# A change to a kernel

A Trainium2 kernel in raw Bass. Each change is traced through the code before it is run; then its result is given, and at the end why.

## The inputs

From the reference program:

~~~python
D_MODEL = 1024
BATCH = 1
SEQ = 512
DEPTH = 2
GRID_W = 64
CTX_LEN = 256
N_MIXERS = 3
RMS_EPS = 1e-6
CONV_WIDTH = 3
HGRN_HEADS = 8
HGRN_HEAD_DIM = D_MODEL // HGRN_HEADS
HGRN_CHUNK = 32
S5_GROUP = 16
S5_GROUPS = D_MODEL // S5_GROUP
S5_STATE = 64
S5_MIN_STEP = 1e-3
S5_MAX_STEP = 1e-1
S5_CLIP = 1e-4
PEER_HEADS = 8
PEER_NKEYS = 128
PEER_EXPERTS = PEER_NKEYS * PEER_NKEYS
PEER_QDIM = 256
PEER_HALF = PEER_QDIM // 2
PEER_TOPK = 16
PEER_BLOCK = 128
PEER_V_SCALE = 0.5
kernel_name = 'hybrid_conv_hgrn2_s5_peer_dit'
_drawn_inputs = setup_inputs
def setup_inputs(seed: int = 0) -> dict:
    key = jax.random.key(seed)
    ks = iter(jax.random.split(key, 40))
    nrm = lambda shape, scale: scale * jax.random.normal(next(ks), shape, jnp.float32)
    n_a, n_b, n_c = (_n_layers_of(kk) for kk in range(N_MIXERS))
    D = D_MODEL
    inv = D ** -0.5
    G, P, GC = S5_GROUPS, S5_STATE, S5_GROUP
    lam_im0 = math.pi * jnp.arange(P, dtype=jnp.float32)
    return {
        'x': nrm((BATCH, SEQ, D), 1.0),
        'c': nrm((BATCH, D), 1.0),
        'ctx': nrm((BATCH, CTX_LEN, D), 1.0),
        'c_ctx': nrm((D,), 1.0),
        'ada_w': nrm((DEPTH, D, 6 * D), 0.5 * inv),
        'ada_b': nrm((DEPTH, 6 * D), 0.02),
        'norm1_g': 1.0 + nrm((DEPTH, D), 0.02),
        'norm2_g': 1.0 + nrm((DEPTH, D), 0.02),
        'conv_w_in': nrm((n_a, D, 3 * D), inv),
        'conv_k': nrm((n_a, CONV_WIDTH, D), CONV_WIDTH ** -0.5),
        'conv_w_out': nrm((n_a, D, D), inv),
        'hgrn_w_in': nrm((n_b, D, 5 * D), inv),
        'hgrn_lb': nrm((DEPTH, 2, D), 0.1),
        'hgrn_norm_g': 1.0 + nrm((n_b, D), 0.02),
        'hgrn_w_out': nrm((n_b, D, D), inv),
        's5_lambda_re': -0.5 + nrm((n_c, 2, G, P), 0.01),
        's5_lambda_im': lam_im0 + nrm((n_c, 2, G, P), 0.01),
        's5_log_step': jax.random.uniform(next(ks), (n_c, 2, G), jnp.float32, math.log(S5_MIN_STEP), math.log(S5_MAX_STEP)),
        's5_b_re': nrm((n_c, G, P, GC), (2 * GC) ** -0.5),
        's5_b_im': nrm((n_c, G, P, GC), (2 * GC) ** -0.5),
        's5_c_re': nrm((n_c, 2, G, GC, P), (2 * P) ** -0.5),
        's5_c_im': nrm((n_c, 2, G, GC, P), (2 * P) ** -0.5),
        's5_d': nrm((n_c, D), 1.0),
        's5_w_glu': nrm((n_c, D, 2 * D), inv),
        'peer_w_q': nrm((DEPTH, D, PEER_HEADS * PEER_QDIM), inv),
        'peer_keys': nrm((DEPTH, PEER_HEADS, 2, PEER_NKEYS, PEER_HALF), PEER_HALF ** -0.5),
        'peer_u': nrm((DEPTH, PEER_EXPERTS, D), inv),
        'peer_v': nrm((DEPTH, PEER_EXPERTS, D), PEER_V_SCALE),
        'final_g': 1.0 + nrm((D,), 0.02),
    }
def setup_inputs(seed=0):
    import zlib
    import numpy as np
    out = dict(_drawn_inputs(seed))
    spreads = {}
    factors = {'ctx': 8.0,
     'c_ctx': 8.0,
     'norm1_g': 2.881,
     'norm2_g': 26.456,
     'hgrn_lb': 8.0,
     'hgrn_norm_g': 42.514,
     'final_g': 2.717}
    for name, (base, spread) in spreads.items():
        noise = np.random.default_rng([zlib.crc32(name.encode()), seed]).standard_normal(out[name].shape)
        drawn = base * np.exp(spread * noise) if base else spread * noise
        out[name] = __import__('jax').numpy.asarray(drawn.astype(out[name].dtype))
    for name, factor in factors.items():
        out[name] = (out[name] * factor).astype(out[name].dtype)
    return out
~~~

## The kernel

This version passes the check below. Parts that the changes do not touch are left out, as marked.

~~~python
from contextlib import ExitStack
import concourse.bass as bass
from concourse import mybir
from concourse.alu_op_type import AluOpType as ALU
ACT = mybir.ActivationFunctionType
# ... lines 6 to 11 stand in the diff
KC = D // P
SEQ, CTX = 512, 256
TOK = SEQ + CTX
GRID_W = 64
HEADS = 8
TOPK = 16
NKEYS = 128
LISTS = 2 * HEADS
CHUNK = 32
XCH = SEQ // CHUNK
CCH = CTX // CHUNK
NCH = XCH + CCH
EPS = 1e-6
LOWEST = -3.0e38
RAW = 4
SPLIT = 2
STAGE_T = 32
# ... lines 29 to 38 stand in the diff
class Trunk:
    def __init__(self, nc, ctx, a):
        self.nc, self.a = nc, a
        def sb(name, shape, dt=F32):
            return ctx.enter_context(nc.sbuf_tensor(name, shape, dt))
        def sem(name):
            return ctx.enter_context(nc.semaphore(name))
# ... lines 46 to 51 left out
        self.raw = sb("w_raw", [P, RAW, D])
        self.w_hi = sb("w_hi", [P, SPLIT, D], F32R)
        self.w_lo = sb("w_lo", [P, SPLIT, D], F32R)
        self.ident = sb("ident", [P, P])
        self.ones = sb("ones", [P, P])
        self.iota = sb("iota", [P, P])
# ... lines 58 to 62 left out
        self.psum = ctx.enter_context(nc.psum_tensor("psum", [P, 8, 512], F32))
        self.raw_in = [sem(f"raw_in{i}") for i in range(RAW)]
        self.raw_at = [0] * RAW
        self.rows_in = [sem(f"rows_in{i}") for i in range(max(UBUF, *VBUF))]
        self.rows_at = [0] * len(self.rows_in)
        self.hi_done = sem("w_hi_done")
        self.lo_done = sem("w_lo_done")
        self.tile_done = sem("tile_product_done")
        self.acc_free = [sem(f"acc_free{x}") for x in range(2)]
        self.settled = sem("settled")
        self.tiles = 0
    def sem(self, name):
        self.own.append(self.own_ctx.enter_context(self.nc.semaphore(name)))
        return self.own[-1]
    def retire(self):
        with self.nc.Block() as block:
            @block.gpsimd
            def _(pool):
                for s in self.own:
                    pool.sem_clear(s)
        self.own = []
        self.own_ctx.close()
    def settle(self, eng):
        eng.sem_inc(self.settled, 1)
    def load(self, sp, src, i, slot, n_raw, turn):
        sp.wait_ge(self.lo_done, i + (self.tiles + RAW - n_raw + 1))
        sp.dma_start(self.raw[:, slot, :], src).then_inc(self.raw_in[slot], 16)
    def hi(self, act, i, slot, s, turn):
        act.wait_ge(self.raw_in[slot], turn * 16 + (self.raw_at[slot] + 16))
        act.wait_ge(self.tile_done, i + (self.tiles + 1))
        act.activation(self.w_hi[:, s, :], self.raw[:, slot, :], ACT.Copy).then_inc(self.hi_done, 1)
    def lo(self, pool, i, slot, s):
        pool.wait_ge(self.hi_done, i + (self.tiles + 1))
        pool.tensor_tensor(self.w_lo[:, s, :], self.raw[:, slot, :], self.w_hi[:, s, :].bitcast(F32),
                           ALU.subtract).then_inc(self.lo_done, 1)
    def context_h(self, scope, tag):
        self.hc_hi = scope.enter_context(self.nc.sbuf_tensor("hc_hi" + tag, [P, KC, CTX], F32R))
        self.hc_lo = scope.enter_context(self.nc.sbuf_tensor("hc_lo" + tag, [P, KC, CTX], F32R))
    def moving(self, tokens):
        x = [(self.h_hi[:, :, 0:min(tokens, SEQ)], self.h_lo[:, :, 0:min(tokens, SEQ)])]
        return x + ([(self.hc_hi[:], self.hc_lo[:])] if tokens == TOK else [])
    def product(self, pe, i, s, moving, ks=range(KC)):
        if ks[0] == 0:
            pe.wait_ge(self.lo_done, i + (self.tiles + RAW + 1))
            pe.wait_ge(self.acc_free[s], i // 2 + (self.tiles // 2 + 1))
        for k in ks:
            wh = self.w_hi[:, s, k * P:(k + 1) * P]
            wl = self.w_lo[:, s, k * P:(k + 1) * P]
            for n, (hi, lo) in enumerate(moving):
                out = self.psum[:, 2 * s + n, 0:hi.shape[2]]
                pe.matmul(out, wh, hi[:, k], start=(k == 0), stop=False)
                pe.matmul(out, wh, lo[:, k], start=False, stop=False)
                last = pe.matmul(out, wl, hi[:, k], start=False, stop=(k == KC - 1))
        if ks[-1] == KC - 1:
            last.then_inc(self.tile_done, 1)
    def wait_product(self, eng, i):
        eng.wait_ge(self.tile_done, i + (self.tiles + SPLIT + 1))
    def acc(self, s, tokens):
        return self.psum[:, 2 * s:2 * s + 2, :].rearrange("p b n -> p (b n)")[:, 0:tokens]
    def count_rows(self, n, slots):
        for x in range(slots):
            self.rows_at[x] += 16 * len(range(x, n, slots))
    def end_stage(self, n, n_raw):
        self.tiles += n
        for s in range(n_raw):
            self.raw_at[s] += 16 * n // n_raw
def norm_scales(t, dve, layer, done):
    for n in range(2):
        at = 24 * n + KC
        dve.scalar_tensor_tensor(out=t.gs[:, layer, n], in0=t.mod[:, layer, :, at:at + KC], scalar=1.0,
                                 in1=t.gains[:, 2 * n + layer].unsqueeze(1).to_broadcast([P, 2, KC]),
                                 op0=ALU.add, op1=ALU.mult).then_inc(done, 1)
def stage_setup(t):
    nc, a = t.nc, t.a
    with ExitStack() as ctx:
        sb = lambda n, s, d=F32: ctx.enter_context(nc.sbuf_tensor(n, s, d))
# ... lines 139 to 145 left out
        row = sb("mod_row", [2, 6 * D])
        aw = sb("ada_w", [P, 3, KC, 512])
        small_in, x_in = t.sem("small_in"), t.sem("x_in")
        aw_in = [t.sem(f"ada_in{i}") for i in range(3)]
        const_done, id_zero = t.sem("const_done"), t.sem("id_zero")
        silu_done, row_mm, row_out = t.sem("silu_done"), t.sem("row_mm"), t.sem("row_out")
        flipped, mod_done, lb_step, lb_exp = t.sem("flipped"), t.sem("mod_done"), t.sem("lb_step"), t.sem("lb_exp")
        N = 6 * D // 512
        with nc.Block() as block:
            @block.sync
            def _(sp):
# ... lines 157 to 160 left out
                with sp.Fori(0, N // 3) as q:
                    for s in range(3):
                        sp.wait_ge(row_mm, q * 3 + (s + 1))
                        sp.dma_start(aw[:, s], a["ada_w"][bass.ds(q * 3 + s, 1)].rearrange(
# ... lines 165 to 169 left out
            def _(pool):
                pool.memset(t.ident[:], 0.0).then_inc(id_zero, 1)
# ... lines 172 to 180 left out
            def _(act):
# ... lines 182 to 185 left out
                with act.Fori(0, N // 2) as q:
                    for s in range(2):
                        act.wait_ge(row_mm, q * 2 + (3 + s + 1))
                        act.activation(row[:, bass.ds(q * 1024 + s * 512, 512)], t.psum[0:2, s, :],
                                       ACT.Copy).then_inc(row_out, 1)
            @block.tensor
            def _(pe):
                pe.sem_inc(row_mm, 3)
                pe.sem_inc(row_out, 2)
                pe.sem_inc(t.lo_done, RAW)
                pe.sem_inc(t.tile_done, SPLIT)
# ... lines 197 to 239 left out
def stage_norm(t, layer, n, tokens):
# ... lines 241 to 245 left out
    with ExitStack() as ctx:
        sb = lambda nm, s, d=F32: ctx.enter_context(nc.sbuf_tensor(nm + tag, s, d))
# ... lines 248 to 254 left out
        xn_done, hi_done, lo_done = (t.sem(s + tag) for s in ("xn_", "hi_", "lo_"))
        stored = t.sem("stored" + tag) if final else None
        h_hi, h_lo = (t.h_hi, t.hc_hi), (t.h_lo, t.hc_lo)
        shift = lambda k, c: t.mod[:, layer, c, 24 * n + k:24 * n + k + 1]
        with nc.Block() as block:
            @block.scalar
            def _(act):
# ... lines 262 to 266 left out
                act.activation(rs[:], t.acc(0, tokens), ACT.Sqrt, bias=t.eps[:],
                               scale=1.0 / D).then_inc(root, 1)
# ... lines 269 to 326 left out
def stage_conv(t, y_hi, y_lo):
    nc = t.nc
    T = TOK
    n = 3 * KC
    BODY = 12
    ADA_SLOTS = 6
    ADA = 48 * BODY // n
    with ExitStack() as ctx:
        sb = lambda nm, s, d=F32: ctx.enter_context(nc.sbuf_tensor(nm, s, d))
# ... lines 336 to 342 left out
        product = sb("ada_product", [P, D])
        dots = sb("ada_dots", [P, 2, ADA])
# ... lines 345 to 351 left out
        with nc.Block() as block:
# ... lines 353 to 399 left out
            def _(dve):
# ... lines 401 to 405 left out
                def ada(q, j):
# ... lines 407 to 409 left out
                    row = aw[:, j % ADA_SLOTS]
# ... lines 411 to 505 left out
def stage_rank(t, layer, tokens, top, top_i, h_tok):
    nc = t.nc
    blocks = tokens // P
    n, BODY = LISTS, 4
    tag = f"r{layer}"
    with ExitStack() as ctx:
        sb = lambda nm, s, d=F32: ctx.enter_context(nc.sbuf_tensor(nm + tag, s, d))
# ... lines 513 to 519 left out
        S = SPARSE[layer]
# ... lines 521 to 524 left out
        with nc.Block() as block:
# ... lines 526 to 538 left out
            def _(pe):
                pe.wait_ge(k_in, 16)
                def turn_h(pe):
# ... lines 542 to 568 left out
            def _(act):
                act.sem_inc(s_done, 1)
                act.sem_inc(taken, 2)
                def query(c, i):
                    t.wait_product(act, c)
                    act.wait_ge(s_mm, c + 1)
                    act.activation(qT[:, i % 2], t.acc(i % SPLIT, tokens),
                                   ACT.Copy).then_inc(q_done, 1)
                    act.wait_ge(q_done, c + 1)
                    act.sem_inc(t.acc_free[i % SPLIT], 1)
                def score(c, i):
# ... lines 580 to 586 left out
                    act.wait_ge(s_cp, (c + 1) * ((blocks + 3) // 4))
                    act.sem_inc(s_done, 1)
                act.sem_inc(s_mm, 2)
                for i in range(SPLIT):
                    t.hi(act, i, i % RAW, i % SPLIT, 0)
                for s in range(S):
                    act.wait_ge(h_turned, s + 1)
                    act.activation(h_tok[:, s], t.psum[:, 6:8, :].rearrange("p b n -> p (b n)"),
                                   ACT.Copy).then_inc(h_tok_done, 1)
# ... lines 596 to 607 left out
            def _(dve):
                for s in range(S):
                    t0 = tokens - (S - s) * P
                    hi, lo = (t.hc_hi, t.hc_lo) if t0 >= SEQ else (t.h_hi, t.h_lo)
                    at = slice(t0 % SEQ, t0 % SEQ + P)
                    dve.tensor_tensor(h_sum[:, s], hi[:, :, at].bitcast(F32), lo[:, :, at].bitcast(F32),
                                      ALU.add).then_inc(h_sum_done, 1)
                with dve.Fori(0, n // BODY) as q:
                    for i in range(BODY):
# ... lines 617 to 620 left out
                        for b in range(blocks):
                            dve.max(t8[:, s, b, 0], sc[:, s, b]).then_inc(rank, 1)
                        dve.wait_ge(rank, c * (5 * blocks) + blocks)
                        t.settle(dve)
                        for b in range(blocks):
                            dve.max_index(i8[:, s, b, 0], t8[:, s, b, 0], sc[:, s, b]).then_inc(rank, 1)
                        dve.wait_ge(rank, c * (5 * blocks) + 2 * blocks)
                        t.settle(dve)
                        for b in range(blocks):
                            dve.match_replace(sc[:, s, b], t8[:, s, b, 0], sc[:, s, b], LOWEST).then_inc(rank, 1)
                        dve.wait_ge(rank, c * (5 * blocks) + 3 * blocks)
                        t.settle(dve)
                        for b in range(blocks):
                            dve.max(t8[:, s, b, 1], sc[:, s, b]).then_inc(rank, 1)
                        dve.wait_ge(rank, c * (5 * blocks) + 4 * blocks)
                        t.settle(dve)
                        for b in range(blocks):
                            dve.max_index(i8[:, s, b, 1], t8[:, s, b, 1], sc[:, s, b]).then_inc(rank, 1)
                        dve.wait_ge(rank, c * (5 * blocks) + 5 * blocks)
                        dst = lambda x: x[:, :, bass.ds(c, 1), :].rearrange("p b a k -> p b (a k)")
                        dve.tensor_copy(dst(top), t8[:, s].rearrange("p b a k -> p b (a k)")).then_inc(taken_v, 1)
                        dve.tensor_copy(dst(top_i), i8[:, s].rearrange("p b a k -> p b (a k)")).then_inc(taken_v, 1)
                        dve.wait_ge(taken_v, c * 2 + 2)
                        dve.sem_inc(taken, 1)
        t.end_stage(n, RAW)
def stage_gates(t, layer, tokens, top, top_i, h_tok, idx, weight, g_dram, act_dram):
    nc = t.nc
    S = SPARSE[layer]
# ... lines 649 to 726 stand in the diff
                    between()
                    flat = lambda h: cand[:, h].rearrange("p a b -> p (a b)")
                    for part in range(2):
                        o = 8 * part
                        t.settle(dve)
                        for h in range(HEADS):
                            last = dve.max(best[:, h, o:o + 8], flat(h))
                        step(last)
                        between()
                        t.settle(dve)
                        for h in range(HEADS):
                            last = dve.max_index(pos[:, h, o:o + 8], best[:, h, o:o + 8], flat(h))
                        step(last)
                        between()
                        if part == 0:
                            t.settle(dve)
                            for h in range(HEADS):
                                last = dve.match_replace(flat(h), best[:, h, 0:8], flat(h), LOWEST)
                            step(last)
                            between()
                    pf = pos[:].rearrange("p h k -> p (h k)")
                    dve.tensor_single_scalar(half_u[:, 0], pf, 4, ALU.logical_shift_right)
                    step(dve.tensor_single_scalar(half_u[:, 1], pf, 15, ALU.bitwise_and))
                    dve.tensor_copy(topf[:], top_i[:, b])
                    step(dve.tensor_copy(half[:], half_u[:]))
# ... lines 752 to 757 stand in the diff
                            bc(t.iota[:, 0:K].unsqueeze(1).unsqueeze(1), [P, HEADS, K, K]), ALU.is_equal))
                        between()
                        step(dve.tensor_tensor(pick[:], pick[:], bc(tf[:, :, c, :].unsqueeze(2), [P, HEADS, K, K]),
                                               ALU.mult))
# ... lines 762 to 854 stand in the diff
                    act.sem_inc(stored[x], 16)
                    act.sem_inc(spilled[x], 16)
                def ahead(c):
                    t.wait_product(act, c)
                    if c + SPLIT < NKEYS:
                        t.hi(act, c + SPLIT, (c + SPLIT) % RAW, c % SPLIT, (c + SPLIT) // RAW)
                    act.wait_ge(spilled[c % 2], 16 * (c // 2 + 1))
# ... lines 862 to 867 stand in the diff
                        act.wait_ge(stored[s % 2], 16 * (s // 2 + 1))
                    act.wait_ge(g_mm, g + 1)
                    act.activation(stage[:, s % 2, :, 4 * x:4 * x + 4],
                                   t.psum[:, 4 + g % 2, :].rearrange("p (t j) -> p j t", j=NKEYS),
                                   ACT.Copy).then_inc(g_cp, 1)
# ... lines 873 to 921 stand in the diff
                    sp.wait_ge(stored[x], 16 * (n // 2 + 1))
        t.count_rows(dots, UBUF)
        t.end_stage(NKEYS, RAW)
def stage_experts(t, layer, tokens, idx, weight, g_dram, act_dram):
    nc = t.nc
    S = SPARSE[layer]
    Td = tokens - S * P
    NB = VBUF[layer]
    tag = f"e{layer}"
    n = NKEYS
    last_q = n // QUAD - 1
    A = 4
    with ExitStack() as ctx:
        sb = lambda nm, s, d=F32: ctx.enter_context(nc.sbuf_tensor(nm + tag, s, d))
        gt = sb("gt", [P, 2, QUAD * Td])
        act_f = sb("act_f", [P, A, Td])
# ... lines 938 to 941 left out
        g_in = t.sem("g_in" + tag)
        act_in = [t.sem(f"act_in{x}{tag}") for x in range(A)]
        v_in, v_at = t.rows_in, list(t.rows_at)
        gated, ahi_done, alo_done = (t.sem(x + tag) for x in ("gated", "ahi_done", "alo_done"))
        v_used, sum_zero, turned, out_done = (t.sem(x + tag) for x in ("v_used", "sum_zero", "turned", "out_done"))
        with nc.Block() as block:
            @block.sync
            def _(sp):
                def act_load(c, x):
                    sp.wait_ge(alo_done, c + 1)
                    sp.dma_start(act_f[:, x], act_dram[bass.ds(c, 1)].rearrange("a p x -> p (a x)")).then_inc(
                        act_in[x], 16)
                def quad_load(q):
                    sp.wait_ge(gated, q * QUAD + 1)
                    sp.dma_start(gt[:, bass.ds(q % 2, 1), :].rearrange("p a x -> p (a x)"),
                                 g_dram[bass.ds(q, 1)].rearrange("a i n x -> i (a n x)")).then_inc(g_in, 16)
                def quad(q, more):
                    for i in range(QUAD):
                        c = q * QUAD + i
# ... lines 961 to 968 left out
                sp.sem_inc(alo_done, A)
                sp.sem_inc(gated, QUAD + 1)
# ... lines 971 to 977 left out
            def _(pool):
                rows = t.a[f"peer_v{layer}"].rearrange("j i d -> (j i) d")
                pool.memset(acc[:], 0.0).then_inc(sum_zero, 1)
                for d in range(S * n):
                    if d >= NB:
                        pool.wait_ge(v_used, S + d - NB + 1)
                    pool.indirect_dma_start(
                        out=vbuf[:, d % NB], out_offset=None, in_=rows,
                        in_offset=bass.IndirectOffsetOnAxis(ap=idx[:, d % S, d // S:d // S + 1], axis=0)).then_inc(
                            v_in[d % NB], 16)
            @block.tensor
            def _(pe):
                def quad(q, begin, end):
                    for i in range(QUAD):
                        c, s = q * QUAD + i, i % 2
                        pe.wait_ge(alo_done, c + (A + 1))
                        pe.wait_ge(t.lo_done, c + (t.tiles + RAW + 1))
# ... lines 995 to 1033 left out
            def _(dve):
                def gate(q, c, i, x):
# ... lines 1036 to 1041 left out
                def low(c, x):
                    dve.wait_ge(ahi_done, c + 1)
                    dve.tensor_tensor(a_lo[:, x % 2], act_f[:, x], a_hi[:, x % 2].bitcast(F32),
                                      ALU.subtract).then_inc(alo_done, 1)
                def add_row(q, c, i, s):
                    slot = (i * S + s) % NB
                    turn = 16 * (QUAD * S // NB)
# ... lines 1049 to 1089 left out
def stage_hgrn(t, y):
# ... lines 1091 to 1102 left out
    with ExitStack() as ctx:
        sb = lambda nm, s, d=F32: ctx.enter_context(nc.sbuf_tensor(nm, s, d))
# ... lines 1105 to 1124 left out
        S = {x: t.sem("h_" + x) for x in names}
# ... lines 1126 to 1136 left out
        with nc.Block() as block:
# ... lines 1138 to 1144 left out
            def _(pool):
# ... lines 1146 to 1167 left out
                def lo(q, j):
                    t.lo(pool, q * BODY + j, j % N_RAW, j % SPLIT)
                def turn(q, u, more):
                    if more:
                        for i in range(PER if more == 1 else PER - SPLIT):
                            lo(q, PER * (u + 1) + SPLIT + i)
# ... lines 1174 to 1177 left out
            def _(pe):
# ... lines 1179 to 1231 left out
                def turn(q, u, more):
                    h = q * 2 + u
                    nxt = lambda i: tile(q, u + 1, i) if more else None
                    nxt(0)
                    to_tokens(h, 0)
                    nxt(1)
                    for d in range(2):
                        to_tokens(h, d + 1)
                        scores(h, d)
                    if more:
                        at = (q, u + 1)
                        tile(*at, 2, range(KC // 2))
                        steps = [(i, k) for i in range(2, 5) for k in range(KC)][KC // 2:-KC // 2]
                        parts = [steps[x * len(steps) // 5:(x + 1) * len(steps) // 5] for x in range(5)]
                        key_values(h, [[(at + (i,), [k]) for i, k in part] for part in parts])
                    else:
                        key_values(h, None)
                    output(h)
                    if more:
                        tile(*at, 4, range(KC // 2, KC))
                    pe.wait_ge(S["osq"], h + 1)
                    pe.matmul(bank(2), t.ones[:], osq, start=True, stop=True).then_inc(S["osum"], 1)
# ... lines 1254 to 1260 left out
            def _(act):
                def hi(q, j):
                    t.hi(act, q * BODY + j, j % N_RAW, j % SPLIT, q * (BODY // N_RAW) + j // N_RAW)
                def evac(q, u, i, more=1):
# ... lines 1265 to 1267 left out
                    T = TOK if i < 3 else SEQ
# ... lines 1269 to 1287 left out
                def turn(q, u, more):
                    h = q * 2 + u
                    nxt = lambda i: evac(q, u + 1, i, more) if more else None
                    for d in range(2):
                        act.wait_ge(S["b_done"], h * 2 + (d + 1))
                        act.wait_ge(S["d2"], h * 2 + (d + 1))
                        act.activation(e[d][:], e[d][:], ACT.Exp).then_inc(S["d2_exp"], 1)
                        act.wait_ge(S["d1"], h * 2 + (d + 1))
                        act.activation(km[d][:], qm[d][:], ACT.Exp, scale=-1.0).then_inc(S["d1_exp"], 1)
                        act.wait_ge(S["d1_exp"], h * 4 + (2 * d + 1))
                        act.activation(qm[d][:], qm[d][:], ACT.Exp).then_inc(S["d1_exp"], 1)
                    for d in range(2):
                        act.activation(qd[d][:], b[d][:, 0:SEQ], ACT.Exp).then_inc(S["b_exp"], 1)
                        act.activation(dc[d][:].unsqueeze(2), av(b[d])[:, :, LAST[d]:LAST[d] + 1],
                                       ACT.Exp).then_inc(S["dc_done"], 1)
                    nxt(0)
                    copy_tokens(h, 0)
                    nxt(1)
                    copy_tokens(h, 1)
                    copy_tokens(h, 2)
                    if more:
                        logs(h + 1)
                    nxt(2)
                    act.wait_ge(S["qd_done"], h * 2 + 2)
                    nxt(3)
                    act.wait_ge(S["o_mm"], h + 1)
                    act.activation(o, t.psum[:, 7], ACT.Copy).then_inc(S["o_cp"], 1)
                    act.wait_ge(S["o_cp"], h + 2)
                    act.activation(osq, o, ACT.Square).then_inc(S["osq"], 1)
                    nxt(4)
                    act.wait_ge(S["osum"], h + 1)
                    act.activation(orn, t.psum[:, 6], ACT.Sqrt, bias=t.eps[:], scale=1.0 / P).then_inc(S["oroot"], 1)
# ... lines 1320 to 1327 left out
            def _(dve):
# ... lines 1329 to 1342 left out
                def turn(q, u, more):
# ... lines 1344 to 1359 left out
                    for r in range(ROWS):
                        rows = slice(r * CHUNK, (r + 1) * CHUNK)
# ... lines 1362 to 1377 left out
                    at = 0
# ... lines 1379 to 1411 left out
def stage_split(t, y):
    nc = t.nc
    hi_done, lo_done = t.sem("y_hi_done"), t.sem("y_lo_done")
# ... lines 1415 to 1426 left out
def hybrid_trunk(nc, a):
    with ExitStack() as ctx:
        t = Trunk(nc, ctx, a)
        dense = [T - S * P for T, S in zip((TOK, SEQ), SPARSE)]
        g_dram = [nc.dram_tensor(f"gates{i}", [GROUPS, P, T // STAGE_T, QUAD * STAGE_T], F32, kind="Internal").ap()
                  for i, T in enumerate(dense)]
        act_dram = [nc.dram_tensor(f"acts{i}", [NKEYS, P, T], F32, kind="Internal").ap() for i, T in enumerate(dense)]
        stage_setup(t)
        for layer, tokens in enumerate((TOK, SEQ)):
# ... lines 1436 to 1449 left out
            with ExitStack() as pick:
                S = SPARSE[layer]
                sb = lambda n, s, d=F32: pick.enter_context(nc.sbuf_tensor(f"{n}{layer}", s, d))
                idx, weight = sb("expert_idx", [P, S, P], U32), sb("expert_weight", [P, S, P])
                with ExitStack() as lists:
                    sb = lambda n, s, d=F32: lists.enter_context(nc.sbuf_tensor(f"{n}{layer}", s, d))
                    h_tok = sb("h_tok", [P, S, D])
# ... lines 1457 to 1467 left out
def kernel(**inputs):
# ... lines 1469 to 1475 left out
    def tiles(w):
# ... lines 1477 to 1514 left out
~~~

## The check

Each version is built for the chip and then run in the instruction-level simulator with its race detector on. The run must end, and the outputs must be finite and agree with the reference within bounds. A version can fail by a data race, a semaphore race, a deadlock, NaN or inf, wrong values, a read of memory that it has not written, or a refusal by the build. The simulator fills memory that was never written with NaN and refuses most reads of bytes that still belong to an earlier tile.

## Change 1, to the kernel above

~~~diff
--- before.py
+++ after.py
@@ -6,6 +6,7 @@
 AX = mybir.AxisListType
 F32 = mybir.dt.float32
 F32R = mybir.dt.float32r
+BF16 = mybir.dt.bfloat16
 U32 = mybir.dt.uint32
 P = 128
 D = 1024
@@ -29,10 +30,8 @@
 QUAD = 4
 GROUPS = NKEYS // QUAD
 SPARSE = (2, 1)
-LEAD = (16, 8)
-PRE = (12, 16)
-OH_BODY = ((2, 4), (6, 8))
-UBUF = 6
+LEAD = (16, 20)
+UBUF = 5
 VBUF = (8, 4)
 def banks(tokens):
     return [(t0, min(512, tokens - t0)) for t0 in range(0, tokens, 512)]
@@ -649,78 +648,117 @@
     blocks = tokens // P
     dense = blocks - S
     Td = dense * P
-    lead, pre = LEAD[layer], PRE[layer]
+    lead = LEAD[layer]
     per = (NKEYS - lead) // dense
-    body, groups = OH_BODY[layer]
-    gap = body * KC // groups
-    rounds = (per - pre) // body
     GB = P // 4
-    assert lead + dense * per == NKEYS and pre + rounds * body == per and rounds * groups == GB
+    gap = per * KC // GB
+    assert lead + dense * per == NKEYS and per * KC == gap * GB
     tag = f"g{layer}"
     K = TOPK
     STAGES, STAGE_G = P // STAGE_T, STAGE_T // 4
+    EQ, OJ = 3, 2
     dots = S * P
     moving = t.moving(Td)
     with ExitStack() as ctx:
         sb = lambda nm, s, d=F32: ctx.enter_context(nc.sbuf_tensor(nm + tag, s, d))
         cand = sb("cand", [P, HEADS, K, K])
-        pick = sb("pick", [P, HEADS, K, K])
+        pick = cand
         best = sb("best", [P, HEADS, K])
         pos = sb("pos", [P, HEADS, K], U32)
         half_u = sb("half_u", [P, 2, HEADS * K], U32)
         half = sb("half", [P, 2, HEADS * K])
         topf = sb("topf", [P, LISTS, K])
-        sel = sb("sel", [P, 3, HEADS * K])
+        sel = sb("sel", [P, 4, HEADS * K])
         ex = sb("ex", [P, HEADS, K])
         den = sb("den", [P, HEADS])
-        selT = sb("selT", [P, 3, P])
-        oi = sb("oi", [P, 8, P])
-        oj = sb("oj", [P, 8, P])
+        gate_T = sb("gate_T", [P, 2, 2, P])
+        eq_i = sb("eq_i", [P, EQ, 4, P], F32R)
+        eq_j = sb("eq_j", [P, EQ, 4, P], BF16)
+        oj = sb("oj", [P, OJ, 2, 4, P], F32R)
         stage = sb("stage", [P, 2, NKEYS, STAGE_T])
         act_f = sb("act_g", [P, 2, Td])
         ubuf = sb("u_rows", [P, UBUF, D])
         pre_act = sb("pre_act", [P, S, P])
+        h_row = t.psum[:, 1:4:2, :]
         gelu_done = t.sem("gelu_done" + tag)
         spilled = [t.sem(f"spilled{x}{tag}") for x in range(2)]
-        dv, ex_in, ex_done = (t.sem(x + tag) for x in ("dv", "ex_in", "ex_done"))
-        sel_T, selT_cp, oh_ready, g_mm, g_cp = (t.sem(x + tag) for x in ("sel_T", "selT_cp", "oh_ready", "g_mm", "g_cp"))
+        dv, ex_in, ex_done, h_ready = (t.sem(x + tag) for x in ("dv", "ex_in", "ex_done", "h_ready"))
+        sel_ready, sel_T, oh_ready, oj_ready = (t.sem(x + tag) for x in ("sel_ready", "sel_T", "oh_ready", "oj_ready"))
+        g_mm, g_cp = (t.sem(x + tag) for x in ("g_mm", "g_cp"))
         stored = [t.sem(f"stored{x}{tag}") for x in range(2)]
         idx_done, u_used, pre_gelu = (t.sem(x + tag) for x in ("idx_done", "u_used", "pre_gelu"))
         u_in, u_at = t.rows_in, list(t.rows_at)
-        DV = 1 + 5 + 2 + 1 + 2 * 3 + 3 + 1
-        def first(b):
-            return lead + b * per
-        def groups_in(c):
-            r = (c - lead) % per - pre
-            if c < lead or r < 0:
-                return []
-            b, at = (c - lead) // per, r // body * groups
-            return [b * GB + at + x for x in range(groups) if (x * gap + gap // 2) // KC == r % body]
+        END = NKEYS * KC
+        def start(b):
+            return (lead + b * per) * KC
+        def at(g):
+            return start(g // GB) + g % GB * gap + gap // 2
+        group_at = {at(g): g for g in range(dense * GB)}
+        turn_at = {start(b) - 12: b for b in range(dense)}
+        order = [(lead * KC // 2, True, 0), (lead * KC - 14, False, 0)]
+        for b in range(1, max(dense, S)):
+            order += [(start(b - 1) + per * KC // 3 * 2 // (2 if b < dense else 1), True, b)] if b < S else []
+            order += [(start(b) - 16, False, b)] if b < dense else []
+        def dots_by(p):
+            p0 = lead * KC // 2 + 16
+            return max(0, min(dots, dots * (p - p0) // (END - 16 - p0)))
+        turn_h = [next(p for p in range(END) if dots_by(p) >= P * s) for s in range(1, S)]
+        def on_pool(c):
+            return c < lead or c % 2
         with nc.Block() as block:
             @block.vector
             def _(dve):
                 bc = lambda ap, shape: ap.to_broadcast(shape)
-                steps, low, dotted = [0], [0], [0]
+                steps, here, dotted, turned = [0], [0], [0], [0]
                 def step(ins):
                     steps[0] += 1
                     ins.then_inc(dv, 1)
                     dve.wait_ge(dv, steps[0])
-                def lows(upto):
-                    while low[0] < min(upto, NKEYS):
-                        c = low[0]
+                def low(c):
+                    if c < NKEYS and not on_pool(c):
+                        dve.wait_ge(t.lo_done, c + (t.tiles + RAW))
                         t.lo(dve, c, c % RAW, c % SPLIT)
-                        low[0] += 1
                 def dots_to(upto):
-                    while dotted[0] < min(upto, dots):
+                    while dotted[0] < upto:
                         d = dotted[0]
                         s, r = d // P, d % P
+                        if r == 0:
+                            dve.wait_ge(h_ready, s + 1)
                         dve.wait_ge(u_in[d % UBUF], u_at[d % UBUF] + 16 * (d // UBUF + 1))
-                        row = ubuf[:, d % UBUF]
-                        dve.scalar_tensor_tensor(out=row, in0=row, scalar=1.0, in1=h_tok[:, s], op0=ALU.mult,
+                        row = ubuf[:, d % UBUF].rearrange("p (b n) -> p b n", b=2)
+                        dve.scalar_tensor_tensor(out=row, in0=row, scalar=1.0, in1=h_row, op0=ALU.mult,
                                                  op1=ALU.mult,
                                                  accum_out=pre_act[:, s, r:r + 1]).then_inc(u_used, 1)
                         dotted[0] += 1
-                def select(b, between):
+                def sel_in(b):
+                    dve.wait_ge(sel_T, b + 1)
+                    if b >= 2:
+                        dve.wait_ge(oj_ready, (b - 1) * GB)
+                    step(dve.tensor_copy(gate_T[:, b % 2].rearrange("p c x -> p (c x)"),
+                                         t.psum[:, 6 + b % 2, 2 * P:4 * P]))
+                def one_hots(g):
+                    b, r = g // GB, g % GB * 4
+                    if g % GB == 0:
+                        sel_in(b)
+                    if g >= EQ:
+                        dve.wait_ge(g_mm, g - EQ + 1)
+                        dve.wait_ge(oj_ready, g - EQ + 1)
+                    for c, eq in ((0, eq_i), (1, eq_j)):
+                        x = t.psum[:, 6 + b % 2, c * P + r:c * P + r + 4]
+                        last = dve.tensor_tensor(eq[:, g % EQ], bc(t.iota[:].unsqueeze(1), [P, 4, P]),
+                                                 bc(x.unsqueeze(2), [P, 4, P]), ALU.is_equal)
+                    last.then_inc(oh_ready, 1)
+                def advance(upto):
+                    while here[0] < min(upto, END):
+                        p = here[0]
+                        if p % KC == 0:
+                            low(p // KC + 1)
+                        if p + 14 in group_at:
+                            one_hots(group_at[p + 14])
+                        if p % 2:
+                            dots_to(dots_by(p))
+                        here[0] += 1
+                def select(b, sparse, between):
                     tb = top[:, b].rearrange("p (h c) k -> p h c k", c=2)
                     step(dve.tensor_tensor(cand[:], bc(tb[:, :, 0, :].unsqueeze(3), [P, HEADS, K, K]),
                                            bc(tb[:, :, 1, :].unsqueeze(2), [P, HEADS, K, K]), ALU.add))
@@ -752,6 +790,8 @@
                     step(dve.tensor_tensor(ex[:], best[:], bc(best[:, :, 0:1], [P, HEADS, K]), ALU.subtract))
                     dve.sem_inc(ex_in, 1)
                     tf = topf[:].rearrange("p (h c) k -> p h c k", c=2)
+                    if turned[0]:
+                        dve.wait_ge(sel_T, turned[0])
                     for c in range(2):
                         step(dve.tensor_tensor(
                             pick[:], bc(half[:, c].rearrange("p (h k) -> p h k", k=K).unsqueeze(3), [P, HEADS, K, K]),
@@ -762,93 +802,60 @@
                         between()
                         step(dve.tensor_reduce(sel[:, c].rearrange("p (h k) -> p h k", k=K), pick[:], AX.X, ALU.add))
                         between()
-                    dve.wait_ge(ex_done, (b + S) % blocks + 1)
+                    return sparse
+                for n, (end, sparse, b) in enumerate(order):
+                    begin, calls = here[0], [0]
+                    def between():
+                        calls[0] += 1
+                        advance(begin + (end - begin) * calls[0] // 13)
+                    select(dense + b if sparse else b, sparse, between)
+                    dve.wait_ge(ex_done, n + 1)
                     step(dve.tensor_reduce(den[:], ex[:], AX.X, ALU.add))
                     step(dve.reciprocal(den[:], den[:]))
-                    gate = sel[:, 2] if b < dense else weight[:, b - dense]
+                    gate = weight[:, b] if sparse else ex[:].rearrange("p h k -> p (h k)")
                     step(dve.tensor_tensor(gate.rearrange("p (h k) -> p h k", k=K), ex[:],
                                            bc(den[:].unsqueeze(2), [P, HEADS, K]), ALU.mult))
-                def one_hots(g):
-                    b, r0 = g // GB, g % GB * 4
-                    if g >= 2:
-                        dve.wait_ge(g_mm, g - 1)
-                    for r in range(r0, r0 + 4):
-                        col = lambda c: selT[:, c, r:r + 1]
-                        dve.tensor_scalar(oi[:, r % 8], t.iota[:], col(0), None, ALU.is_equal)
-                        last = dve.tensor_scalar(oj[:, r % 8], t.iota[:], col(1), col(2), ALU.is_equal, ALU.mult)
-                    last.then_inc(oh_ready, 1)
-                lows(1)
-                for s in range(S):
-                    end = lead * (s + 1) // S
-                    begin, calls = lead * s // S, [0]
-                    def between():
-                        calls[0] += 1
-                        lows(2 + begin + (end - begin) * calls[0] // 12)
-                    select(dense + s, between)
-                    step(dve.scalar_tensor_tensor(out=idx[:, s], in0=sel[:, 1], scalar=float(NKEYS), in1=sel[:, 0],
-                                                  op0=ALU.mult, op1=ALU.add))
-                    dve.sem_inc(idx_done, 1)
-                    lows(2 + end - 1)
-                early = dots // dense * pre // per // 2
-                for b in range(dense):
-                    d0, d1 = dots * b // dense, dots * (b + 1) // dense
-                    calls = [0]
-                    def between():
-                        calls[0] += 1
-                        lows(first(b) + 1 + pre * calls[0] // 13)
-                        dots_to(d0 + early * calls[0] // 12)
-                    select(b, between)
-                    lows(first(b) + pre)
-                    dve.wait_ge(sel_T, b + 1)
-                    if b:
-                        dve.wait_ge(g_mm, b * GB)
-                    step(dve.tensor_copy(selT[:], t.psum[:, 6, 0:3 * P].rearrange("p (c x) -> p c x", x=P)))
-                    dve.sem_inc(selT_cp, 1)
-                    d2, n = d0 + early, per - pre
-                    lows(first(b) + pre + 1)
-                    for x in range(n):
-                        c = first(b) + pre + x
-                        mine = groups_in(c)
-                        for y, g in enumerate(mine):
-                            one_hots(g)
-                            dots_to(d2 + ((d1 - d2) * (2 * x + y)) // (2 * n))
-                        lows(c + 2)
-                        dots_to(d2 + (d1 - d2) * (x + 1) // n)
-                    dots_to(d1)
-                lows(NKEYS)
+                    if sparse:
+                        step(dve.scalar_tensor_tensor(out=idx[:, b], in0=sel[:, 1], scalar=float(NKEYS),
+                                                      in1=sel[:, 0], op0=ALU.mult, op1=ALU.add))
+                        dve.sem_inc(idx_done, 1)
+                    else:
+                        step(dve.tensor_copy(sel[:, 2].bitcast(F32R), gate))
+                        step(dve.tensor_tensor(sel[:, 3].bitcast(F32R), gate, sel[:, 2], ALU.subtract))
+                        dve.sem_inc(sel_ready, 1)
+                        turned[0] += 1
+                    advance(end)
+                advance(END)
+                dots_to(dots)
                 for s in range(S):
                     dve.wait_ge(pre_gelu, s + 1)
                     step(dve.tensor_tensor(weight[:, s], weight[:, s], pre_act[:, s], ALU.mult))
             @block.tensor
             def _(pe):
-                pe.sem_inc(g_cp, 2)
-                pe.sem_inc(selT_cp, 1)
-                up = lambda c, s, ks=range(KC): t.product(pe, c, s, moving, ks)
-                with pe.Fori(0, lead // 2) as q:
-                    for i in range(2):
-                        up(q * 2 + i, i)
-                with pe.Fori(0, dense) as b:
-                    with pe.Fori(0, pre // 2) as q:
-                        for i in range(2):
-                            up(b * per + q * 2 + (lead + i), i)
-                    pe.wait_ge(dv, b * (DV) + (S * DV + DV - 1))
-                    pe.wait_ge(selT_cp, b + 1)
-                    for c in range(3):
-                        last = pe.transpose(t.psum[:, 6, c * P:(c + 1) * P], sel[:, c], t.ident[:])
+                def turn(b):
+                    pe.wait_ge(sel_ready, b + 1)
+                    if b >= 2:
+                        pe.wait_ge(oh_ready, (b - 1) * GB)
+                    for c in range(4):
+                        last = pe.transpose(t.psum[:, 6 + b % 2, c * P:(c + 1) * P], sel[:, c], t.ident[:])
                     last.then_inc(sel_T, 1)
-                    with pe.Fori(0, rounds) as r:
-                        for i in range(body):
-                            for k in range(KC):
-                                if (i * KC + k) % gap == gap // 2:
-                                    x = (i * KC + k) // gap
-                                    u = x % 2
-                                    pe.wait_ge(oh_ready, b * GB + r * groups + (x + 1))
-                                    pe.wait_ge(g_cp, b * GB + r * groups + (x + 1))
-                                    for j in range(4):
-                                        last = pe.matmul(t.psum[:, 4 + u, j * P:(j + 1) * P], oi[:, 4 * u + j],
-                                                         oj[:, 4 * u + j], start=True, stop=True)
-                                    last.then_inc(g_mm, 1)
-                                up(b * per + r * body + (lead + pre + i), i % 2, [k])
+                def group(g):
+                    pe.wait_ge(oj_ready, g + 1)
+                    if g >= 2:
+                        pe.wait_ge(g_cp, g - 1)
+                    for j in range(4):
+                        for x in range(2):
+                            last = pe.matmul(t.psum[:, 4 + g % 2, j * P:(j + 1) * P], eq_i[:, g % EQ, j],
+                                             oj[:, g % OJ, x, j], start=(x == 0), stop=(x == 1))
+                    last.then_inc(g_mm, 1)
+                for c in range(NKEYS):
+                    for k in range(KC):
+                        p = c * KC + k
+                        if p in turn_at:
+                            turn(turn_at[p])
+                        if p in group_at:
+                            group(group_at[p])
+                        t.product(pe, c, c % SPLIT, moving, [k])
             @block.scalar
             def _(act):
                 for x in range(2):
@@ -862,6 +869,16 @@
                     act.activation(act_f[:, c % 2], t.acc(c % SPLIT, Td), ACT.Gelu).then_inc(gelu_done, 1)
                     act.wait_ge(gelu_done, c + 1)
                     act.sem_inc(t.acc_free[c % SPLIT], 1)
+                def scale_group(g):
+                    act.wait_ge(oh_ready, g + 1)
+                    if g >= OJ:
+                        act.wait_ge(g_mm, g - OJ + 1)
+                    b, r = g // GB, g % GB * 4
+                    for j in range(4):
+                        for x in range(2):
+                            last = act.activation(oj[:, g % OJ, x, j], eq_j[:, g % EQ, j], ACT.Copy,
+                                                  scale=gate_T[:, b % 2, x, r + j:r + j + 1])
+                    last.then_inc(oj_ready, 1)
                 def store_group(g):
                     s, x = g // STAGE_G, g % STAGE_G
                     if x == 0:
@@ -873,49 +890,77 @@
                 def exps(n):
                     act.wait_ge(ex_in, n + 1)
                     act.activation(ex[:], ex[:], ACT.Exp).then_inc(ex_done, 1)
+                def h_copy(s):
+                    if s:
+                        act.wait_ge(u_used, s * P)
+                    act.activation(h_row, h_tok[:, s].rearrange("p (b n) -> p b n", b=2),
+                                   ACT.Copy).then_inc(h_ready, 1)
                 for i in range(SPLIT):
                     t.hi(act, i, i, i, 0)
-                exp_at = [lead * (s + 1) // S - 2 for s in range(S)] + [first(b) + pre - 4 for b in range(dense)]
-                for c in range(NKEYS):
-                    for n, at in enumerate(exp_at):
-                        if at == c:
-                            exps(n)
-                    for g in groups_in(c):
+                h_copy(0)
+                exp_at = {end - 6: n for n, (end, _, _) in enumerate(order)}
+                for p in range(END):
+                    if p in exp_at:
+                        exps(exp_at[p])
+                    if p in turn_h:
+                        h_copy(turn_h.index(p) + 1)
+                    if p + 8 in group_at:
+                        scale_group(group_at[p + 8])
+                    if p - 2 in group_at:
+                        store_group(group_at[p - 2])
+                    if p % KC == KC - 1:
+                        ahead(p // KC)
+                for g in range(dense * GB):
+                    if at(g) + 2 >= END:
                         store_group(g)
-                    ahead(c)
                 for s in range(S):
                     act.wait_ge(u_used, (s + 1) * P)
                     act.activation(pre_act[:, s], pre_act[:, s], ACT.Gelu).then_inc(pre_gelu, 1)
             @block.gpsimd
             def _(pool):
                 rows = t.a[f"peer_u_rows{layer}"].rearrange("j i d -> (j i) d")
-                for d in range(dots):
-                    if d % P == 0:
-                        pool.wait_ge(idx_done, d // P + 1)
-                    if d >= UBUF:
-                        pool.wait_ge(u_used, d - UBUF + 1)
-                    pool.indirect_dma_start(
-                        out=ubuf[:, d % UBUF], out_offset=None, in_=rows,
-                        in_offset=bass.IndirectOffsetOnAxis(ap=idx[:, d // P, d % P:d % P + 1], axis=0)).then_inc(
-                            u_in[d % UBUF], 16)
+                asked = 0
+                for c in range(NKEYS):
+                    if on_pool(c):
+                        pool.wait_ge(t.lo_done, c + (t.tiles + RAW))
+                        t.lo(pool, c, c % RAW, c % SPLIT)
+                    upto = dots if c == NKEYS - 1 else dots_by(c * KC) + UBUF
+                    if c * KC < lead * KC // 2 + 8:
+                        upto = 0
+                    while asked < min(dots, upto):
+                        d = asked
+                        if d % P == 0:
+                            pool.wait_ge(idx_done, d // P + 1)
+                        if d >= UBUF:
+                            pool.wait_ge(u_used, d - UBUF + 1)
+                        pool.indirect_dma_start(
+                            out=ubuf[:, d % UBUF], out_offset=None, in_=rows,
+                            in_offset=bass.IndirectOffsetOnAxis(ap=idx[:, d // P, d % P:d % P + 1],
+                                                                axis=0)).then_inc(u_in[d % UBUF], 16)
+                        asked += 1
             @block.sync
             def _(sp):
                 def load(c):
                     name, x = ("peer_u", c) if c < NKEYS else ("peer_v", c - NKEYS)
                     t.load(sp, t.a[f"{name}{layer}"][x], c, c % RAW, RAW, None)
+                def store(g):
+                    s = g // STAGE_G
+                    sp.wait_ge(g_cp, g + 1)
+                    sp.dma_start(g_dram[:, :, s].rearrange("g i x -> i g x"),
+                                 stage[:, s % 2].rearrange("p (g j) t -> p g (j t)", j=QUAD)).then_inc(stored[s % 2], 16)
                 for i in range(RAW):
                     load(i)
-                for c in range(NKEYS):
-                    for g in groups_in(c):
-                        if g % STAGE_G == STAGE_G - 1:
-                            s = g // STAGE_G
-                            sp.wait_ge(g_cp, g + 3)
-                            sp.dma_start(g_dram[:, :, s].rearrange("g i x -> i g x"),
-                                         stage[:, s % 2].rearrange("p (g j) t -> p g (j t)", j=QUAD)).then_inc(
-                                             stored[s % 2], 16)
-                    sp.wait_ge(gelu_done, c + 1)
-                    sp.dma_start(act_dram[c], act_f[:, c % 2]).then_inc(spilled[c % 2], 16)
-                    load(c + RAW)
+                for p in range(END):
+                    g = group_at.get(p - 4, 0)
+                    if g % STAGE_G == STAGE_G - 1:
+                        store(g)
+                    if p % KC == KC - 1:
+                        c = p // KC
+                        sp.wait_ge(gelu_done, c + 1)
+                        sp.dma_start(act_dram[c], act_f[:, c % 2]).then_inc(spilled[c % 2], 16)
+                        load(c + RAW)
+                if at(dense * GB - 1) + 4 >= END:
+                    store(dense * GB - 1)
                 n = dense * STAGES
                 for x in range(2):
                     sp.wait_ge(spilled[x], 16 * (NKEYS // 2 + 1))
~~~

### Trace

1. The hunks, in order.
 - Constants: `BF16` added; `LEAD=(16, 20)`, `UBUF=5`; `PRE` and `OH_BODY` removed.
 - Sizes: `gap = per * KC // GB`, `EQ, OJ = 3, 2`. `pick = cand`; `sel` has 4 rows; `selT`, `oi` and the old `oj` go; `gate_T`, `eq_i`, `eq_j` and a new `oj` come; `h_row` is PSUM banks 1 and 3.
 - Schedule: a position `p = c*KC + k`, with `at`, `group_at`, `turn_at`, `order`, `dots_by`, `turn_h` and `on_pool`.
 - Vector: `advance` interleaves `low`, `one_hots` and `dots_to`; new waits on `sel_T`, `ex_done`, `g_mm`, `oj_ready`, `h_ready`.
 - Tensor: unrolled tiles; `turn` fills bank 6 or 7, `group` bank 4 or 5.
 - Scalar: `scale_group`, `h_copy`, and `exps` at `end - 6`.
 - Pool: a share of `lo` plus the row gathers. Sync: position-driven stores.

2. Space. Per partition the removals are `pick` 8 KiB, `oi` and `oj` 4 KiB each, `selT` 1.5 KiB and one `ubuf` slot 4 KiB: 21.5 KiB. The additions are `gate_T` 2, `eq_i` 6, `eq_j` 3, `oj` 8 and `sel` 0.5 KiB: 19.5 KiB. The stage shrinks by 2 KiB.

3. Do the asserts hold? Layer 0: tokens 768, S=2, dense=4, per=(128-16)/4=28, gap=28*8/32=7, and 224=7*32. Layer 1: dense=3, per=(128-20)/3=36, gap=9, and 288=9*32. Both hold.

4. Is bank 1 or 3 used by the products? `moving(Td)` has Td=512 or 384, so one pair only; the outputs are banks 0 and 2. `h_row` is clear of them. `scalar_tensor_tensor` reads one PSUM tensor and one SBUF tensor; the Trainium skill's PSUM page allows Vector one PSUM tensor input. `h_copy(1)` waits `u_used` 128, which follows the last dot with the old row, and the dot at r=0 waits `h_ready` s+1. Closed.

5. `lo_done` now has two incrementing engines. Pool owns c<lead and odd c, Vector even c from lead. Both wait `t.lo_done >= c + (t.tiles + RAW)` before `lo(c)`, which is exactly all earlier ones after the RAW seed. Each increment is ordered after the one before; no mix remains.

6. Banks 6 and 7: `turn(b)` for b>=2 waits `oh_ready` (b-1)*GB, after the last comparison that reads b-2's bank. `sel_in(b)` waits `sel_T` b+1. `gate_T[:, b % 2]` is rewritten only after `oj_ready` (b-1)*GB. Tensor and Vector stay ordered on each bank.

7. Ring slots: `one_hots(g)` waits `g_mm` g-2 and `oj_ready` g-2, so group g-3 is consumed before slot g%3 is rewritten. `scale_group(g)` waits `g_mm` g-1, so group g-2 is consumed before slot g%2. `group(g)` waits `g_cp` g-1, the copy of group g-2 out of the same bank. Closed by those counts.

8. Row gathers: Pool asks up to `dots_by(c*KC) + 5`. In layer 0 p0=80 and the rate is 256/928=0.276 per position, about 2.2 per tile, and the oldest slot it waits for is `u_used` `dots_by(c*KC)`, which Vector reaches by position c*KC+1. Vector's `low(c+1)` there needs Pool's `lo(c)`, issued before those gathers. No cycle here.

9. Does the handshake of `select` with Scalar fit the positions? Layer 0: start(0)=128, start(1)=352, start(2)=576, start(3)=800. `order` is (64, sparse 0), (114, dense 0), (128+74=202, sparse 1), (336, dense 1), (560, dense 2), (784, dense 3). Vector does `advance(begin + (end - begin) * calls[0] // 13)` at each `between()`, then `dve.wait_ge(ex_done, n + 1)`, and only later `advance(end)`. The calls to `between`: one after `cand`, three in part 0, two in part 1, three for each of two c: 12.

10. Scalar runs `exps(n)` at position end-6, and before that every `scale_group` whose position is at(g)-8. Each opens with `act.wait_ge(oh_ready, g + 1)`. Vector issues `one_hots(g)` at at(g)-14. So by `ex_done` Vector must have gone through end-13 or so.

11. First entry, n=0: begin 0, 64*12//13=59; group 0 is at 131, so Scalar needs none before 58. n=1: begin 64, L=50, 46 gives 110; `exps` at 108 lies before group 0's scale at 123. n=2: begin 114, L=88, 81 gives 195; `exps` at 196, scales before it reach at(g)<=203, and the last such group, 201=131+70, has its comparison at 187<195. n=3: begin 202, L=134, 123 gives 325; `exps` at 330, groups up to 337; the last, 334=131+203, has its comparison at 320. All four go through.

12. n=4 (dense 2): begin=336, end=560, L=224. After call 12, `upto` = 336+224*12//13 = 336+206 = 542, so positions 336 to 541 are executed. Groups of b=1 are at 355+7r: r=28 gives 551 (comparison at 537, done), r=29 gives 558 (comparison at 544, not done). This is g=32+29=61. Scalar handles it at 558-8=550, ahead of `exps(4)` at 560-6=554.

13. The cycle: Scalar at 550 waits `oh_ready >= 62`. The only increment of `oh_ready` is `last.then_inc(oh_ready, 1)` in `one_hots`, and the 62nd is in Vector's position 544, behind its wait `ex_done >= 5`. The only increment of `ex_done` is in `exps`; the fifth is in Scalar's position 554, behind position 550. The Trainium skill's PSUM page says the Scalar and Vector queues are strict FIFO, so neither engine can pass its wait.

14. Could a missed `between()` close it? The `select` body is printed whole between the diff and the listing: the hunk at 752 has only the `ex` step, `ex_in`, `tf` and the `sel_T` wait before the loop, with no further call. Even a 13th call placed elsewhere is not in the text. The count 12 against divisor 13 leaves 18 positions, more than the 12 that the offsets 14, 8 and 6 tolerate. Entry n=5 has the same shape: 560+206=766, while the group at 782 needs 768.

15. Weighing: the ring slots, PSUM banks and `lo_done` ordering close by their waits, and space shrinks. The mixed float32r and bf16 operands are a small risk of refusal by the build. The Vector and Scalar cycle at layer 0's third dense block does not depend on timing, so the forecast is that the run stops there.

Verdict before the run: it deadlocks (chance of passing: 5 in 100).

### Result

The version deadlocked.

~~~text
DeadlockException: Deadlock detected!
simulate(): machine quiescent with 12 timeline(s) still parked — deadlock:
  Core 0: ACT waits for DVE, DVE waits for ACT.
  The program has branches, so an instruction said to be still to come may never run.
  Core 0: ACT is stuck at I-11643 (Activation, kernel.py:896): u_usedg0 (Sem194) is 127 and must be >= 128. DVE I-5004 (TensorScalarPtr, kernel.py:729) would add 1, but comes 9 instructions after I-4988, where DVE is stuck; 128 more instructions would add to it.
  Core 0: DVE is stuck at I-4988 (TensorReduce, kernel.py:813): ex_doneg0 (Sem183) is 4 and must be >= 5. ACT I-11667 (Activation, kernel.py:892) would add 1, but comes 17 instructions after I-11643, where ACT is stuck; 1 more instruction would add to it.
  Core 0: SP is stuck at I-14478 (DMACopy, kernel.py:960): gelu_doneg0 (Sem178) is 68 and must be >= 69
~~~

## Trying a fix

Steps 12 and 13 found this: Vector stops after position 541, with `ex_doneg0` 4 of 5. Scalar meets an earlier wait than position 550: `h_copy(1)` at 544 needs `u_usedg0` 128, has 127, and Vector's 128th dot is due at 545. Sync's 68 follows. Vector must `advance(end)` before waiting.

~~~diff
--- before.py
+++ after.py
@@ -810,4 +810,5 @@
                         advance(begin + (end - begin) * calls[0] // 13)
                     select(dense + b if sparse else b, sparse, between)
+                    advance(end)
                     dve.wait_ge(ex_done, n + 1)
                     step(dve.tensor_reduce(den[:], ex[:], AX.X, ALU.add))
@@ -825,5 +826,4 @@
                         dve.sem_inc(sel_ready, 1)
                         turned[0] += 1
-                    advance(end)
                 advance(END)
                 dots_to(dots)
~~~

Vector now runs every position before `end`, so both the 128th dot and comparison 61 precede the wait. `ex_in` is already raised, so Scalar passes `exps(n)` without the postponed work. The Tensor turn at `start(b) - 12` and its `sel_in` lie beyond `end`, so neither is needed early. Counts and space are unchanged. Layer 1, with gap 9, follows the same order; what remains is a fault hidden behind the stop. Chance of passing: 84 in 100.

The patched version passed the check.

The pass confirms the cure: Vector works through `end` before it waits, and the waits on the far side keep their meaning; the patched version was not run on a chip. "Vector must `advance(end)` before waiting" is too strong: by the printed waits, an earlier `exp_at`, soon after the position of the sixth `between()`, would serve too. It gives up the split that left a select's last positions until after `sel_ready` or `idx_done`, which now come behind them.

## Why change 1 failed

The rule is that an engine may block for an answer only after giving all that the other needs before it; the Trainium skill's PSUM page has both queues strict FIFO. Before the change `exps` stood at `first(b) + pre - 4` while `lows` had reached `first(b) + 1 + pre * 12 // 13`. In the block's first `pre` tiles Scalar had no groups, and there was no `h_copy`, so `exps` stood behind no work that Vector had yet to give. A chip would hang too (not run).

The trace in hindsight. The trace found the cycle but named the wrong Scalar wait. Steps 9 to 12 decided it and hold. Step 13 is false in "Scalar at 550 waits `oh_ready >= 62`": Scalar never reaches 550; it stops at 544 in `h_copy(1)`. Step 4 quoted that very wait but tested it only for overwriting the row, and step 10 listed only `scale_group` ahead of `exps`. The scale at 550 would have blocked next, and step 14's 782 against 766 recounts correctly; the patched version's `advance(end)` covers both. Step 15's "mixed float32r and bf16 operands" meet in no matmul: `group` multiplies `eq_i` by `oj`, both F32R, and the bf16 `eq_j` is read only by Scalar's `scale_group`. The build refused nothing, since the simulator ran, and the patched version's pass settles the positions after the stop.

To carry over. When two engines' hand-written schedules exchange values, list every wait that one places ahead of its answer, buffer-refill waits included, and compare each with how far the other has advanced when it blocks for that answer.
